# A change to a kernel

A Trainium2 kernel in raw Bass. Each change is traced through the code before it is run; then its result is given, and at the end why.

## The inputs

From the reference program:

~~~python
D_MODEL = 1024
BATCH = 1
SEQ = 256
DEPTH = 1
N_MIXERS = 4
EPS = 1e-6
CONV_WIDTH = 31
HGRN_EXPAND = 128
HGRN_HEADS = D_MODEL // HGRN_EXPAND
HGRN_CHUNK = 64
POOL_WINDOWS = (2, 4, 8, 16)
POOL_GROUPS = len(POOL_WINDOWS)
POOL_DIM = D_MODEL // POOL_GROUPS
SB_HEADS = 16
SB_HEAD_DIM = D_MODEL // SB_HEADS
SB_BLOCK = 128
MOE_GROUPS = 4
MOE_EXPERTS_PER_GROUP = 8
MOE_EXPERTS = MOE_GROUPS * MOE_EXPERTS_PER_GROUP
MOE_TOP_K = 2
MOE_HIDDEN = D_MODEL // 2
MOE_BLOCK = 128
DEPTH_2 = 2
N_A = DEPTH_2 // 2
N_B = DEPTH_2 - N_A
H_A = 16
NOPE_A = 64
ROPE_A = 32
V_A = 64
Q_LORA = 768
KV_LORA = 256
WIDTH_A = H_A * V_A
QBLOCK = 128
H_B = 16
HD_B = 64
WIDTH_B = H_B * HD_B
MOBA_BLOCK = 256
MOBA_TOPK = 3
QCHUNK = 8
THETA = 10000.0
LN_EPS = 1e-5
RMS_EPS = 1e-6
ALPHA = (2 * DEPTH_2) ** 0.25
BETA = (8 * DEPTH_2) ** (-0.25)
_drawn_inputs = setup_inputs
def setup_inputs(seed=0):
    out = dict(first_inputs(seed))
    for name, value in second_inputs(seed + 1).items():
        if name != "x":
            out[name + "_2"] = value
    return out
def setup_inputs(seed=0):
    import zlib
    import numpy as np
    out = dict(_drawn_inputs(seed))
    spreads = {}
    factors = {'ada_b': 3.007,
     'norm_mix_g': 5.403,
     'conv_b_in': 8.0,
     'conv_b_dw': 7.356,
     'conv_ln_g': 4.909,
     'conv_ln_b': 6.692,
     'moe_b_rg': 8.0,
     'moe_b_re': 8.0,
     'mla_q_norm_2': 8.0,
     'mla_kv_norm_2': 8.0}
    for name, (base, spread) in spreads.items():
        noise = np.random.default_rng([zlib.crc32(name.encode()), seed]).standard_normal(out[name].shape)
        drawn = base * np.exp(spread * noise) if base else spread * noise
        out[name] = __import__('jax').numpy.asarray(drawn.astype(out[name].dtype))
    for name, factor in factors.items():
        out[name] = (out[name] * factor).astype(out[name].dtype)
    return out
~~~

## The kernel

This version passes the check below. Parts that the changes do not touch are left out, as marked.

~~~python
from contextlib import ExitStack
import numpy as np
import concourse.bass as bass
from concourse import mybir
ALU = mybir.AluOpType
ACT = mybir.ActivationFunctionType
F32 = mybir.dt.float32
I32 = mybir.dt.int32
AX = mybir.AxisListType
P = 128
T = 256
NT = T // P
D = 1024
KD = D // P
TAPS = 31
EXPERTS = 32
# ... lines 17 to 19 left out
KF = HIDDEN // P
SLOTS_A = 2 * T
WIN = 64
# ... lines 23 to 28 left out
HEADS = 16
NOPE, ROPE = 64, 32
QK = NOPE + ROPE
HD = 64
KQ = 768 // P
KKV = 256 // P
SCALE_A = QK ** -0.5
SCALE_B = HD ** -0.5
SLOT = 4096
RING = 9
RING_C = 7
BODY = 3
LOOPS = EXPERTS // BODY
# ... lines 42 to 47 stand in the diff
R_IOTA2 = P + SLOTS_A
R_COLS = 2 * P + SLOTS_A
A_MASK, A_COS, A_SIN = 0, T, 2 * T
A_COLS = 3 * T
B_COS, B_SIN, B_ROT = 0, T, 2 * T
B_COLS = 2 * T + P
LOT0 = [("ada_b", 48), ("conv_b_in", 16), ("norm_mix_g", 8), ("norm_ffn_g", 8), ("final_g", 8),
# ... lines 55 to 66 left out
def two_blocks(nc, A, out):
    with ExitStack() as ctx:
        def sb(name, shape, dt=F32):
            return ctx.enter_context(nc.sbuf_tensor(name, shape, dt))
        sems = {}
        def sem(name):
            if name not in sems:
                sems[name] = ctx.enter_context(nc.semaphore(name))
            return sems[name]
        R0 = RING * SLOT
        R = R0 + KD * T
# ... lines 78 to 84 left out
        ps = [ctx.enter_context(nc.psum_tensor(f"bank{i}", [P, 512], F32)) for i in range(8)]
# ... lines 86 to 94 left out
        xT = area(R0, KD, T)
# ... lines 96 to 122 left out
        qh = area(RING_C * SLOT, HEADS, T)
        kh = area((RING_C + 1) * SLOT, HEADS, T)
        cq = area(R, KQ + KKV, T)
        gate = area(R + 2048, KD, T)
# ... lines 127 to 129 left out
        raw = area(R + 6144, 4, 2 * T)
        prob = area(R + 8192, 4, 3 * P)
        prob_t = area(R + 9728, 4, 3 * P)
        ac = arena[:, R + 11264:R + 11264 + A_COLS]
# ... lines 134 to 139 left out
        kb = area(RING_C * SLOT + 2048, KD, T)
# ... lines 141 to 145 left out
        def slot(s, k=KD, n=512):
            return arena[:, s * SLOT:s * SLOT + k * n].rearrange("p (k n) -> p k n", k=k)
        use, fills, reads = {}, [0] * 8, [0] * 8
        def plan(name, b, readers=1, counted=1):
            use[name] = (b, fills[b], reads[b], reads[b] + readers)
            fills[b] += counted
            reads[b] += readers
# ... lines 153 to 176 left out
        for j in range(KD):
            plan(("gather", j), j % 4)
        BEFORE_EXPERTS = list(reads)
        for n in range(4):
            plan(("acc", n), 4 + n, readers=2, counted=0)
        plan("ms3", 7)
        for j in range(KQ + KKV):
            plan(("cq", j), j % 4)
# ... lines 185 to 199 stand in the diff
                    for j in range(KD):
                        plan(("raw", n, j), j % 4)
# ... lines 202 to 209 stand in the diff
                if 0 <= i - 2 < HEADS:
                    plan(("pt", layer, i - 2), 2 + i % 2)
                if 0 <= i - 3 and (i - 3) % 2 == 0:
                    plan(("o", layer, (i - 3) // 2), 4 + (i - 3) // 2 % 2)
            for j in range(KD):
                plan(("proj2", layer, j), j % 4)
            plan(("mean2", layer), 6, readers=0)
            plan(("var2", layer), 7)
# ... lines 218 to 220 left out
        def may_fill(pe, name):
            b, _, before, _ = use[name]
            if before:
                pe.wait_ge(sem(f"bank{b}_read"), before)
            return ps[b]
        def filled(eng, name):
            b, n, _, _ = use[name]
            eng.wait_ge(sem(f"bank{b}_full"), n + 1)
            return ps[b]
        def full(name):
            return sem(f"bank{use[name][0]}_full")
        def read(name):
            return sem(f"bank{use[name][0]}_read")
        def moved(eng, name):
            b, _, _, after = use[name]
            eng.wait_ge(sem(f"bank{b}_read"), after)
        def cols(w, lo, n, k=KD):
            return w[:, lo:lo + n].rearrange("(k p) n -> p k n", p=P)
        chunks = []
        def chunk(name, s, parts, last):
            chunks.append((name, s, parts, last))
# ... lines 242 to 245 left out
        for i, (kind, n) in enumerate(order):
# ... lines 247 to 253 left out
            else:
                chunk((kind, n), s, [(slot(s), cols(A["conv_w_out"][0], 512 * n, 512))], ("proj1", 4 * n + 3))
        CHUNKS_A = len(chunks)
        assert CHUNKS_A % RING == 0
        def next_c():
            return (RING_C - 1 + len(chunks) - CHUNKS_A) % RING_C
        mw = A["mla_w_in_2"][0]
        for n in range(2):
            s = next_c()
# ... lines 263 to 274 stand in the diff
        for kind, w in (("kv", A["moba_w_kv_2"]), ("in", A["moba_w_in_2"][0])):
            for n in range(4):
                s = next_c()
# ... lines 278 to 284 stand in the diff
            chunk(("wo", 1, n), s, [(slot(s), cols(A["moba_w_o_2"][0], 512 * n, 512))], ("proj2", 1, 4 * n + 3))
        landed, place, count = {}, {}, [0] * RING
        for i, (name, s, parts, _) in enumerate(chunks):
            if i == CHUNKS_A:
                EXPERT_BASE = list(count)
                for e in range(EXPERTS):
                    for m in range(3):
# ... lines 292 to 294 left out
        def arrived(eng, name):
            eng.wait_ge(sem(f"slot{place[name]}"), landed[name])
            return place[name]
# ... lines 298 to 300 left out
        GU_BANK, Y_BANK, T_BANK = ps[0], ps[1], ps[2]
        ACC = ps[4:8]
# ... lines 303 to 311 left out
        def _(sp):
            sp.dma_start(x_tok, A["x"][0].rearrange("(t p) n -> p t n", p=P)).then_inc(sem("x_in"), 16)
            sp.wait_ge(sem("rows_in"), 16 * (len(LOT0) + len(LOT1) + 2))
            def load(i):
                _, s, parts, _ = chunks[i]
                for dst, src in parts:
                    sp.dma_start(dst, src).then_inc(sem(f"slot{s}"), 16)
# ... lines 319 to 370 left out
        def _(pool):
# ... lines 372 to 374 left out
            for j in range(KD):
                for w in range(PE_TAPS):
                    if made >= DIAGS:
                        pool.wait_ge(sem("diag_used"), made - DIAGS + 1)
                    pool.tensor_scalar(diag[:, made % DIAGS, :], ident, col("dw", w * KD + j), 0.0,
                                       ALU.mult, ALU.add).then_inc(sem("diag_ready"), 1)
# ... lines 381 to 388 left out
            def window(e, r, b, ready):
                place = e if r == 0 else e + (4 + EXPERTS * r)
                ranks = small[:, P * r:P * (r + 1)].rearrange("p (q e) -> p q e", q=2 * NT)
                pool.tensor_copy(own[:, b, :].unsqueeze(2), ranks[:, :, bass.ds(e, 1)]).then_inc(sem("own_ready"), 1)
                pool.wait_ge(sem("own_ready"), e + 1 if r == 0 else e * 3 + (EXPERTS + r))
                at = pool.value_load(table[0:1, bass.ds(place, 1)], min_val=0, max_val=SLOTS_A)
                pool.tensor_copy(xw[b], xg[:, :, bass.ds(at, WIN)])
                for t in range(NT):
                    ins = pool.tensor_scalar(weighted[b][:, t, :], rc[:, R_IOTA2:R_IOTA2 + P], own[:, b, t:t + 1],
                                             own[:, b, NT + t:NT + t + 1], ALU.is_equal, ALU.mult)
                ins.then_inc(ready, 1)
# ... lines 400 to 407 left out
            with pool.If(overflow(pool)):
                pool.wait_ge(sem("combined"), 1)
                with pool.Fori(0, EXPERTS) as e:
                    for r in range(1, 4):
                        pool.wait_ge(sem("over_done"), e * 3 + r)
                        window(e, r, 0, sem("over_window"))
# ... lines 414 to 423 stand in the diff
                b = n % 4
                pool.tensor_scalar(prob[:, b, 0:P], prob[:, b, 0:P], srec[:, b, 0:1], 0.0, ALU.mult, ALU.add)
                pool.tensor_scalar(prob[:, b, P:3 * P], prob[:, b, P:3 * P], srec[:, b, 1:2], 0.0,
                                   ALU.mult, ALU.add).then_inc(sem("probs_ready"), 1)
            for i in range(HEADS):
                scale_probs(i)
# ... lines 430 to 438 left out
        def _(act):
# ... lines 440 to 444 left out
            act.dma_start(consts[:, :], A["k_base"]).then_inc(sem("consts_in"), 16)
            for lot, names in ((0, LOT0), (1, LOT1)):
                at = 0
                for name, n in names:
                    act.dma_start(rows[at:at + n, lot, :], rows_of(name)).then_inc(sem("rows_in"), 16)
# ... lines 450 to 454 left out
            act.dma_start(brow[:, 0:GROUPS], A["moe_b_rg"]).then_inc(sem("router_in"), 16)
            act.dma_start(brow[:, GROUPS:GROUPS + EXPERTS], A["moe_b_re"]).then_inc(sem("router_in"), 16)
            def norm_std(name, n, eps):
                bank = filled(act, name)
                to = std if name in ("ms1", "var1", "ms2") else std2
# ... lines 460 to 527 left out
            for j in range(0, KD, 2):
                bank = filled(act, ("gather", j))
                act.activation(xg[:, j, 0:SLOTS_A], bank[:, :], ACT.Copy).then_inc(read(("gather", j)), 1)
            def silu(full_sem, n, done):
                act.wait_ge(full_sem, n)
                act.activation(silu_g, GU_BANK[WIN:2 * WIN, :], ACT.Silu).then_inc(done, 1)
            def move_turned(full_sem, n, b, done):
                act.wait_ge(full_sem, n)
                act.activation(turned_e[b], T_BANK[:, :], ACT.Copy).then_inc(done, 1)
# ... lines 537 to 551 left out
            act.dma_start(ac, A["k_mla"]).then_inc(sem("mla_in"), 16)
            act.dma_start(wrope, cols(mw, D, ROPE)).then_inc(sem("wrope_in"), 16)
            for j in range(KD):
                moved(act, ("acc", j // 2))
                act.activation(sq2[:, j, :], xT[:, j, :], ACT.Square).then_inc(sem("squared3"), 1)
            norm_std("ms3", D, eps6)
            for j in range(KQ + KKV):
                moved(act, ("cq", j))
                act.activation(sq2[:, j, :], cq[:, j, :], ACT.Square).then_inc(sem("squared5"), 1)
            norm_std("msq", KQ * P, eps6)
            act.wait_ge(sem("rstd_ready"), 5)
# ... lines 563 to 590 stand in the diff
                        act.activation(prob[:, b, 0:P], prob[:, b, 0:P], ACT.Exp, bias=smin[:, b, 0:1],
                                       scale=-1.0, accum_out=ssum[:, b, 0:1]).then_inc(sem("exp_done"), 1)
                        act.activation(prob[:, b, P:3 * P], prob[:, b, P:3 * P], ACT.Exp, bias=smin[:, b, 1:2],
                                       scale=-1.0, accum_out=ssum[:, b, 1:2]).then_inc(sem("exp_done"), 1)
                    if i >= 2:
                        n = i - 2
                        name = ("pt", layer, n)
                        bank = filled(act, name)
                        if n >= 4:
                            filled(act, ("o", layer, (n - 4) // 2))
                        act.activation(prob_t[:, n % 4, :], bank[:, 0:3 * P], ACT.Copy).then_inc(read(name), 1)
            def out_norm(layer):
                for j in range(KD):
                    act.wait_ge(sem("centred2"), KD * layer + j + 1)
                    act.activation(sq2[:, j, :], xT[:, j, :], ACT.Square).then_inc(sem("squared4"), 1)
                norm_std(("var2", layer), D, eps5)
                for j in range(KD):
                    act.wait_ge(sem("normed2"), KD * layer + j + 1)
                    to = final if layer else xT
                    act.activation(to[:, j, :], xT[:, j, :], ACT.Identity, bias=col("ln_b_2", KD * layer + j)) \
                        .then_inc(sem("layer_ready"), 1)
            attention(0)
            out_norm(0)
            act.dma_start(bc, A["k_moba"]).then_inc(sem("moba_in"), 16)
            for n in range(2):
                for j in range(KD):
                    name = ("raw", n, j)
                    bank = filled(act, name)
# ... lines 619 to 626 stand in the diff
                    else:
                        act.activation(v[:, w // 2, (w % 2) * 512:(w % 2 + 1) * 512], bank[:, :], ACT.Copy) \
                            .then_inc(read(name), 1)
            attention(1)
            out_norm(1)
            for t in range(NT):
                name = ("out", t, 1)
                bank = filled(act, name)
                act.activation(out_tok[:, t, 512:D], bank[:, :], ACT.Copy).then_inc(sem(f"out_ready{t}"), 1)
        @block.tensor
        def _(pe):
# ... lines 638 to 640 left out
            for j in range(KD):
                bank = may_fill(pe, ("x", j))
                for t in range(NT):
                    mm = pe.transpose(bank[:, t * P:(t + 1) * P], x_tok[:, t, j * P:(j + 1) * P], ident)
                mm.then_inc(full(("x", j)), 1)
            pe.wait_ge(sem("rows_in"), 16 * (len(LOT0) + len(LOT1) + 2))
            bank = may_fill(pe, "par")
            for lot, n, at in ((0, LOT0_ROWS, 0), (1, LOT1_ROWS, LOT0_ROWS), (2, DW_ROWS, COL["dw"]),
                               (3, DW_ROWS, COL["dw"] + DW_ROWS)):
                mm = pe.transpose(bank[:, at:at + n], rows[0:n, lot, :], ident[0:n, 0:n])
            mm.then_inc(full("par"), 1)
            def total(name, src, tiles, ready):
                bank = may_fill(pe, name)
                for k in range(tiles):
                    ready(k)
                    mm = pe.matmul(bank[:, 0:T], ones, src[:, k, :], start=(k == 0), stop=(k == tiles - 1))
                mm.then_inc(full(name), 1)
            def project(name, w, lo, m, rhs, k0=0, n=T, at=0, part=0, tiles=KD, done=True, ready=None):
                bank = ps[use[name][0]]
                for k in range(tiles):
                    if ready:
                        ready(k)
                    mm = pe.matmul(bank[part:part + m, at:at + n], w[:, k, lo:lo + m], rhs[:, k0 + k, :],
                                   start=(k == 0), stop=(k == tiles - 1))
                if done:
                    mm.then_inc(full(name), 1)
            total("ms1", sq, KD, lambda k: pe.wait_ge(sem("squared0"), k + 1))
            def ada(g):
                pe.wait_ge(sem("c_ready"), 1)
                bank = may_fill(pe, ("ada", g))
                for i in range(4):
                    w = slot(arrived(pe, ("ada", 4 * g + i)))
                    for k in range(KD):
                        for c in range(4):
                            mm = pe.matmul(bank[32 * c:32 * c + 32, i * P:(i + 1) * P], cact[:, k, :],
                                           w[:, k, c * P:(c + 1) * P], start=(k == 0), stop=(k == KD - 1),
                                           skip_group_check=True)
                mm.then_inc(full(("ada", g)), 1)
            def ada_columns(g):
                bank = may_fill(pe, ("mod", g))
                moved(pe, ("ada", g))
                for i in range(4):
                    mm = pe.transpose(bank[:, i * P:(i + 1) * P], ada_rows[:, i * P:(i + 1) * P], ident)
# ... lines 684 to 686 left out
            def glu(j):
                w = slot(arrived(pe, ("glu", j // 2)))
                may_fill(pe, ("glu_a", j))
                project(("glu_a", j), w, (j % 2) * P, P, h,
                        ready=(lambda k: pe.wait_ge(sem("h_ready"), k + 1)) if j == 0 else None)
                may_fill(pe, ("glu_g", j))
                project(("glu_g", j), w, 256 + (j % 2) * P, P, h)
            def convolve(j):
# ... lines 695 to 697 left out
                for w in range(PE_TAPS):
                    made = j * PE_TAPS + w
                    pe.wait_ge(sem("diag_ready"), made + 1)
                    mm = pe.matmul(bank[:, (j % 2) * T:(j % 2 + 1) * T], diag[:, made % DIAGS, :],
# ... lines 702 to 762 left out
            def gate_up(b, wu, wg):
                for k in range(KD):
                    for half, w in ((0, wu), (1, wg)):
                        mm = pe.matmul(GU_BANK[half * WIN:(half + 1) * WIN, :], xw[b][:, k, :], w[:, k, :],
                                       start=(k == 0), stop=(k == KD - 1), skip_group_check=True)
                return mm
            def turn(b):
                for t in range(NT):
                    lo = KF * WIN + t * P
                    pe.transpose(T_BANK[:, lo:lo + P], weighted[b][:, t, :], ident)
                for f in range(KF):
                    mm = pe.transpose(T_BANK[:, f * WIN:(f + 1) * WIN], hid[:, f * P:(f + 1) * P],
                                      ident[0:WIN, 0:WIN])
                return mm
            def down(b, w):
                for f in range(KF):
                    for half in range(2):
                        mm = pe.matmul(Y_BANK[half * WIN:(half + 1) * WIN, :], hid_t[b][:, f, :],
                                       w[:, f, half * 512:(half + 1) * 512], start=(f == 0), stop=(f == KF - 1),
                                       skip_group_check=True)
                return mm
            def combine(b):
                for j in range(4):
                    for half in range(2):
                        rows_ = slice(half * WIN, (half + 1) * WIN)
                        mm = pe.matmul(ACC[2 * half + j // 2][:, (j % 2) * T:(j % 2 + 1) * T],
# ... lines 789 to 822 left out
            with pe.If(overflow(pe)):
                with pe.Fori(0, EXPERTS) as e:
                    pe.wait_ge(sem("over_in"), e * 48 + 48)
                    for r in range(3):
                        n = e * 3 + (r + 1)
                        pe.wait_ge(sem("over_window"), n)
                        gate_up(0, slot(1), slot(0)).then_inc(sem("over_gate_up"), 1)
                        pe.wait_ge(sem("over_hidden"), n)
                        turn(0).then_inc(sem("over_turned"), 1)
                        pe.wait_ge(sem("over_turned_moved"), n)
                        down(0, slot(2, KF, D)).then_inc(sem("over_down"), 1)
# ... lines 834 to 836 left out
            for n in range(2):
                w = slot(arrived(pe, ("cq", n)))
                for j in range(4 * n, 4 * n + 4):
                    may_fill(pe, ("cq", j))
                    project(("cq", j), w, (j % 4) * P, P, xT,
                            ready=(lambda k: pe.wait_ge(sem("x_normed"), k + 1)) if j == 0 else None)
            total("msq", sq2, KQ, lambda k: pe.wait_ge(sem("squared5"), k + 1))
            bank = may_fill(pe, "mskv")
            for k in range(KKV):
                pe.wait_ge(sem("squared5"), KQ + k + 1)
                mm = pe.matmul(bank[:, 0:T], ones, sq2[:, KQ + k, :], start=(k == 0), stop=(k == KKV - 1))
            mm.then_inc(full("mskv"), 1)
# ... lines 849 to 859 stand in the diff
                for n in range(2):
                    name = ("v1", t, n)
                    bank = may_fill(pe, name)
                    for k in range(KKV):
                        pe.wait_ge(sem("latent_ready"), KQ + k + 1)
# ... lines 865 to 883 stand in the diff
                        name = ("s", layer, i)
                        bank = may_fill(pe, name)
                        q, k = q_of(i), k_of(i)
# ... lines 887 to 892 stand in the diff
                        bank = may_fill(pe, name)
                        pe.wait_ge(sem("probs_ready"), HEADS * layer + n + 1)
                        for c in range(3):
                            mm = pe.transpose(bank[:, c * P:(c + 1) * P], prob[:, n % 4, c * P:(c + 1) * P], ident)
                        mm.then_inc(full(name), 1)
                    if i >= 3:
                        n = i - 3
                        name = ("o", layer, n // 2)
                        at = HD * (n % 2)
                        bank = may_fill(pe, name) if n % 2 == 0 else ps[use[name][0]]
                        moved(pe, ("pt", layer, n))
                        pe.matmul(bank[at:at + HD, 0:T], v[:, 0, n * HD:(n + 1) * HD], prob_t[:, n % 4, 0:T],
                                  start=True, stop=False, skip_group_check=True)
                        mm = pe.matmul(bank[at:at + HD, P:T], v[:, 1, n * HD:(n + 1) * HD],
                                       prob_t[:, n % 4, T:3 * P], start=False, stop=True, skip_group_check=True)
                        if n % 2:
                            mm.then_inc(full(name), 1)
            def out_layer(layer):
                for n in range(2):
                    w = slot(arrived(pe, ("wo", layer, n)))
                    for j in range(4 * n, 4 * n + 4):
                        may_fill(pe, ("proj2", layer, j))
                        project(("proj2", layer, j), w, (j % 4) * P, P, o,
                                ready=(lambda k: moved(pe, ("o", layer, k))) if j == 0 else None)
                total(("mean2", layer), xT, KD, lambda k: moved(pe, ("proj2", layer, k)))
                total(("var2", layer), sq2, KD, lambda k: pe.wait_ge(sem("squared4"), KD * layer + k + 1))
# ... lines 919 to 932 stand in the diff
                bank = may_fill(pe, name)
                moved(pe, ("raw", n, j))
                pe.matmul(bank[:, 0:T], bc[:, B_ROT:B_ROT + P], raw_b[:, j, :], start=True, stop=True) \
                    .then_inc(full(name), 1)
            for n, kind in enumerate(("kv", "in")):
                for j in range(KD):
# ... lines 939 to 941 left out
                    project(("raw", n, j), w, (j % 4) * P, P, xT,
                            ready=(lambda k: pe.wait_ge(sem("layer_ready"), k + 1)) if n == j == 0 else None)
# ... lines 944 to 948 left out
                if n == 0:
                    ws = [slot(arrived(pe, (kind, 2))), slot(arrived(pe, (kind, 3)))]
                    for t in range(NT):
                        for half in range(2):
                            name = ("v2", t, half)
                            bank = may_fill(pe, name)
                            for k in range(KD):
                                mm = pe.matmul(bank[:, :], xT[:, k, t * P:(t + 1) * P], ws[half][:, k, :],
# ... lines 957 to 967 stand in the diff
                        for n in range(2):
# ... lines 969 to 975 stand in the diff
                    name = ("out", t, half)
                    bank = may_fill(pe, name)
                    for j in range(4):
                        pe.wait_ge(sem("layer_ready"), KD + 4 * half + j + 1)
                        mm = pe.transpose(bank[:, j * P:(j + 1) * P], final[:, 4 * half + j, t * P:(t + 1) * P], ident)
                    mm.then_inc(full(name), 1)
        @block.vector
        def _(dve):
            steps = [0]
            def then(ins):
                steps[0] += 1
                ins.then_inc(sem("vector_step"), 1)
                dve.wait_ge(sem("vector_step"), steps[0])
# ... lines 989 to 1000 left out
            for j in range(KD):
                bank = filled(dve, ("x", j))
                dve.tensor_copy(xT[:, j, :], bank[:, 0:T]).then_inc(read(("x", j)), 1)
            bank = filled(dve, "par")
            dve.tensor_copy(par[:, :], bank[:, 0:PAR]).then_inc(read("par"), 1)
# ... lines 1006 to 1034 left out
            def tap(pair, first_tap, last_tap):
                bank = ps[use[("conv", pair)][0]]
                for w in range(first_tap, last_tap):
                    for c in range(2):
# ... lines 1039 to 1044 left out
                        done = sem("conv_done") if w == taps - 1 else sem("tap_done")
                        to = bank[:, c * T:(c + 1) * T]
# ... lines 1047 to 1181 left out
            for r in range(1, 4):
                lo = EXPERTS + 4 + EXPERTS * (r - 1)
# ... lines 1184 to 1211 left out
            for j in range(KD):
                bank = ACC[j // 2]
                dve.scalar_tensor_tensor(out=xT[:, j, :], in0=bank[:, (j % 2) * T:(j % 2 + 1) * T],
                                         scalar=mod[:, 40 + j:41 + j], in1=xT[:, j, :],
                                         op0=ALU.mult, op1=ALU.add).then_inc(read(("acc", j // 2)), 1)
            rstd = rstd_of("ms3")
            for j in range(KD):
                moved(dve, ("acc", j // 2))
                dve.scalar_tensor_tensor(out=xT[:, j, :], in0=xT[:, j, :], scalar=col("final_g", j), in1=rstd,
                                         op0=ALU.mult, op1=ALU.mult).then_inc(sem("x_normed"), 1)
            for j in range(KQ + KKV):
                bank = filled(dve, ("cq", j))
                dve.tensor_copy(cq[:, j, :], bank[:, 0:T]).then_inc(read(("cq", j)), 1)
            rq = rstd_of("msq")
            for j in range(KQ):
                moved(dve, ("cq", j))
                dve.scalar_tensor_tensor(out=cq[:, j, :], in0=cq[:, j, :], scalar=col("mla_q_norm_2", j), in1=rq,
                                         op0=ALU.mult, op1=ALU.mult).then_inc(sem("latent_ready"), 1)
            rkv = rstd_of("mskv")
            for j in range(KKV):
                moved(dve, ("cq", KQ + j))
                dve.scalar_tensor_tensor(out=cq[:, KQ + j, :], in0=cq[:, KQ + j, :],
                                         scalar=col("mla_kv_norm_2", j), in1=rkv,
                                         op0=ALU.mult, op1=ALU.mult).then_inc(sem("latent_ready"), 1)
            swap = [(i + ROPE // 2) % ROPE for i in range(ROPE)]
            cosA = ac[NOPE:QK, A_COS:A_COS + T]
            sinA = ac[NOPE:QK, A_SIN:A_SIN + T]
            dve.wait_ge(sem("mla_in"), 16)
            moved(dve, "krope")
            k_raw, k_turn = raw[NOPE:QK, 3, 0:T], raw[NOPE:QK, 3, T:2 * T]
            then(dve.stream_shuffle(k_turn, k_raw, swap))
            then(dve.tensor_tensor(k_turn, k_turn, sinA, ALU.mult))
            then(dve.tensor_tensor(k_raw, k_raw, cosA, ALU.mult))
            dve.tensor_tensor(k_raw, k_raw, k_turn, ALU.add).then_inc(sem("krope_ready"), 1)
            for t in range(NT):
# ... lines 1247 to 1267 stand in the diff
                    if i < HEADS:
                        b = i % 4
                        name = ("s", layer, i)
                        bank = filled(dve, name)
                        if i >= 4:
                            filled(dve, ("pt", layer, i - 4))
                        dve.tensor_tensor_reduce(out=prob[:, b, 0:P], in0=bank[:, 0:P], in1=mask[:, P:T],
                                                 scale=-scale, scalar=3e38, op0=ALU.add, op1=ALU.min,
                                                 accum_out=smin[:, b, 0:1]).then_inc(sem("scores_part"), 1)
                        dve.wait_ge(sem("scores_part"), HEADS * layer + i + 1)
                        dve.tensor_tensor_reduce(out=prob[:, b, P:3 * P], in0=bank[:, P:3 * P], in1=mask,
                                                 scale=-scale, scalar=3e38, op0=ALU.add, op1=ALU.min,
                                                 accum_out=smin[:, b, 1:2]).then_inc(read(name), 1)
                    if 1 <= i <= HEADS:
                        b = (i - 1) % 4
                        dve.wait_ge(sem("exp_done"), 2 * (HEADS * layer + i))
                        dve.reciprocal(srec[:, b, :], ssum[:, b, :]).then_inc(sem("sum_inverse"), 1)
                    if i >= 5 and (i - 5) % 2 == 0 and (i - 5) // 2 < HEADS // 2:
                        merge(layer, (i - 5) // 2)
# ... lines 1287 to 1292 stand in the diff
                    name = ("proj2", layer, j)
                    bank = filled(dve, name)
                    dve.scalar_tensor_tensor(out=xT[:, j, :], in0=xT[:, j, :], scalar=ALPHA, in1=bank[:, 0:T],
                                             op0=ALU.mult, op1=ALU.add).then_inc(read(name), 1)
                name = ("mean2", layer)
                bank = filled(dve, name)
                for j in range(KD):
                    dve.scalar_tensor_tensor(out=xT[:, j, :], in0=bank[:, 0:T], scalar=-1.0 / D, in1=xT[:, j, :],
                                             op0=ALU.mult, op1=ALU.add).then_inc(sem("centred2"), 1)
                dve.wait_ge(sem("centred2"), KD * (layer + 1))
                rs = rstd_of(("var2", layer))
                for j in range(KD):
                    dve.scalar_tensor_tensor(out=xT[:, j, :], in0=xT[:, j, :], scalar=col("ln_g_2", KD * layer + j),
                                             in1=rs, op0=ALU.mult, op1=ALU.mult).then_inc(sem("normed2"), 1)
# ... lines 1307 to 1309 left out
            for n in range(2):
                for j in range(KD):
                    name = ("rot", n, j)
                    bank = filled(dve, name)
                    dve.tensor_tensor(turned[:, j, :], bank[:, 0:T], bc[:, B_SIN:B_SIN + T], ALU.mult) \
                        .then_inc(read(name), 1)
                    moved(dve, name)
                    dve.wait_ge(sem("raw_cos"), KD * n + j + 1)
                    to = qb if n else kb
# ... lines 1319 to 1331 left out
def shape_constants():
# ... lines 1333 to 1337 left out
    mask = np.concatenate([np.zeros((P, P)), np.where(i[None, :] <= i[:, None], 0.0, -BIG)], 1)
    def tables(dim):
        inv = np.float32(10000.0) ** (-np.arange(0, dim, 2, dtype=np.float32) / np.float32(dim))
        ang = np.arange(T, dtype=np.float32)[None, :] * inv.astype(np.float32)[:, None]
        ang = np.concatenate([ang, ang], 0)
        return np.cos(ang), np.sin(ang)
    cos, sin = tables(ROPE)
# ... lines 1345 to 1352 stand in the diff
        if m % HD < HD // 2:
            rot[m + HD // 2, m] = -1.0
        else:
            rot[m - HD // 2, m] = 1.0
    moba = np.concatenate([np.tile(cos, (2, 1)), np.tile(sin, (2, 1)), rot], 1)
    return {"k_base": base, "k_route": route, "k_mla": mla, "k_moba": moba}
def kernel(**inputs):
# ... lines 1360 to 1362 left out
    arrays, A = {}, {}
# ... lines 1364 to 1366 left out
    for name, a in given.items():
        arrays[f"in_{name}"] = a
        A[name] = nc.dram_tensor(f"in_{name}", a.shape, mybir.dt.from_np(a.dtype), kind="ExternalInput").ap()
# ... lines 1370 to 1373 left out
~~~

## The check

Each version is built for the chip and then run in the instruction-level simulator with its race detector on. The run must end, and the outputs must be finite and agree with the reference within bounds. A version can fail by a data race, a semaphore race, a deadlock, NaN or inf, wrong values, a read of memory that it has not written, or a refusal by the build. The simulator fills memory that was never written with NaN and refuses most reads of bytes that still belong to an earlier tile.

## Change 1, to the kernel above

~~~diff
--- before.py
+++ after.py
@@ -42,6 +42,7 @@
 PEELED = EXPERTS - LOOPS * BODY
 PE_TAPS = 7
 DIAGS = 8
+GATES_AT = 13
 C_IDENT, C_ONES = 0, P
 R_STRICT, R_IOTA = 0, P
 R_IOTA32 = R_IOTA
@@ -185,15 +186,16 @@
         plan("msq", 7)
         plan("mskv", 6)
         plan("krope", 4)
-        for j in range(KD):
-            plan(("gate1", j), j % 4)
+        for j in range(KD // 2):
+            plan(("gate", 0, j), j % 4)
         for t in range(NT):
             for n in range(2):
                 plan(("v1", t, n), 2 * t + n)
-        for p in range(HEADS // 2):
-            plan(("kn", p), p % 4)
-        for p in range(HEADS // 2):
-            plan(("q", p), p % 4)
+        for g in range(HEADS // 4):
+            plan(("kn", g), g % 4, readers=2)
+        for g in range(HEADS // 4):
+            plan(("qn", g), g % 2, readers=2)
+            plan(("qr", g), 2 + g % 2)
         for layer in (0, 1):
             if layer:
                 for n in range(2):
@@ -202,8 +204,10 @@
                         if j:
                             plan(("rot", n, j - 1), 4 + (j - 1) % 2)
                     plan(("rot", n, KD - 1), 4 + (KD - 1) % 2)
-                    for w in range(KD if n else 4):
-                        plan(("gate2", w) if n else ("v2", w // 2, w % 2), w % 4)
+                    for w in range(4):
+                        plan(("gate", 1, w) if n else ("v2", w // 2, w % 2), w % 4)
+            for half in range(2):
+                plan(("gates", layer, half), 6 + half)
             for i in range(HEADS + 3):
                 if i < HEADS:
                     plan(("s", layer, i), i % 2)
@@ -263,12 +267,13 @@
             chunk(("cq", n), s, [(slot(s), cols(mw, 512 * n, 512))], ("cq", 4 * n + 3))
         for n in range(2):
             s = next_c()
-            chunk(("gate1", n), s, [(slot(s), cols(mw, D + ROPE + 512 * n, 512))], ("gate1", 4 * n + 3))
+            chunk(("gate", 0, n), s, [(slot(s), cols(mw, D + ROPE + 512 * n, 512))],
+                  ("gates", 0, 1) if n else ("gate", 0, 3))
         s = next_c()
-        chunk("ukv", s, [(slot(s, KKV, 2048), cols(A["mla_w_ukv_2"][0], 0, 2048))], ("kn", HEADS // 2 - 1))
+        chunk("ukv", s, [(slot(s, KKV, 2048), cols(A["mla_w_ukv_2"][0], 0, 2048))], ("kn", HEADS // 4 - 1))
         for n in range(4):
             s = next_c()
-            chunk(("uq", n), s, [(slot(s, KQ, 384), cols(A["mla_w_uq_2"][0], 384 * n, 384))], ("q", 2 * n + 1))
+            chunk(("uq", n), s, [(slot(s, KQ, 384), cols(A["mla_w_uq_2"][0], 384 * n, 384))], ("qr", n))
         for n in range(2):
             s = next_c()
             chunk(("wo", 0, n), s, [(slot(s), cols(A["mla_w_o_2"][0], 512 * n, 512))], ("proj2", 0, 4 * n + 3))
@@ -278,7 +283,7 @@
                 if n < 2:
                     last = ("raw", int(kind == "in"), 4 * n + 3)
                 else:
-                    last = ("v2", 1, n - 2) if kind == "kv" else ("gate2", 4 * n - 5)
+                    last = ("v2", 1, n - 2) if kind == "kv" else ("gate", 1, 3) if n == 2 else ("gates", 1, 1)
                 chunk((kind, n), s, [(slot(s), cols(w, 512 * n, 512))], last)
         for n in range(2):
             s = next_c()
@@ -414,10 +419,9 @@
             pool.wait_ge(sem("krope_ready"), 1)
             src = raw[NOPE:QK, 3, 0:T].unsqueeze(1).broadcast_to((ROPE, HEADS, T))
             pool.tensor_copy(kh[NOPE:QK, :, :], src).then_inc(sem("krope_spread"), 1)
-            cosA = ac[NOPE:QK, A_COS:A_COS + T].unsqueeze(1).broadcast_to((ROPE, 2, T))
-            for p in range(HEADS // 2):
-                pool.wait_ge(sem("q_shuffled"), p + 1)
-                pool.tensor_tensor(qh[NOPE:QK, 2 * p:2 * p + 2, :], qh[NOPE:QK, 2 * p:2 * p + 2, :], cosA,
+            for g in range(HEADS // 4):
+                pool.wait_ge(sem("q_shuffled"), g + 1)
+                pool.tensor_tensor(raw[:, g % 2, 0:T], raw[:, g % 2, 0:T], ac[:, A_COS:A_COS + T],
                                    ALU.mult).then_inc(sem("q_cos"), 1)
             def scale_probs(n):
                 pool.wait_ge(sem("sum_inverse"), n + 1)
@@ -563,28 +567,37 @@
             norm_std("mskv", KKV * P, eps6)
             bank = filled(act, "krope")
             act.activation(raw[NOPE:QK, 3, 0:T], bank[NOPE:QK, 0:T], ACT.Copy).then_inc(read("krope"), 1)
-            for j in range(KD):
-                name = ("gate1", j)
+            for j in range(KD // 2):
+                name = ("gate", 0, j)
                 bank = filled(act, name)
                 act.activation(gate[:, j, :], bank[:, 0:T], ACT.Silu).then_inc(read(name), 1)
             for t in range(NT):
                 name = ("v1", t, 0)
                 bank = filled(act, name)
                 act.activation(v[:, t, 0:512], bank[:, :], ACT.Copy).then_inc(read(name), 1)
-            for p in range(HEADS // 2):
-                if p % 2:
-                    continue
-                name = ("kn", p)
+            for g in range(HEADS // 4):
+                name = ("kn", g)
                 bank = filled(act, name)
-                act.activation(kh[0:NOPE, 2 * p:2 * p + 2, :], bank[0:NOPE, :].rearrange("p (h n) -> p h n", h=2),
+                act.activation(kh[0:NOPE, 4 * g:4 * g + 4:2, :], bank[0:NOPE, :].rearrange("p (h n) -> p h n", h=2),
                                ACT.Copy).then_inc(read(name), 1)
-            for p in range(HEADS // 2):
-                name = ("q", p)
+            for g in range(HEADS // 4):
+                name = ("qn", g)
                 bank = filled(act, name)
-                act.activation(qh[0:QK, 2 * p:2 * p + 2, :], bank[0:QK, :].rearrange("p (h n) -> p h n", h=2),
+                act.activation(qh[0:NOPE, 4 * g:4 * g + 4:2, :], bank[0:NOPE, :].rearrange("p (h n) -> p h n", h=2),
                                ACT.Copy).then_inc(read(name), 1)
+                name = ("qr", g)
+                bank = filled(act, name)
+                if g >= 2:
+                    act.wait_ge(sem("q_ready"), g - 1)
+                act.activation(raw[:, g % 2, 0:T], bank[:, 0:T], ACT.Copy).then_inc(read(name), 1)
             def attention(layer):
                 for i in range(HEADS + 2):
+                    if i == GATES_AT:
+                        for half in range(2):
+                            name = ("gates", layer, half)
+                            bank = filled(act, name)
+                            to = gate[:, 4 + 2 * half:6 + 2 * half, :].rearrange("p j n -> p (j n)")
+                            act.activation(to, bank[:, :], ACT.Silu).then_inc(read(name), 1)
                     if i < HEADS:
                         b = i % 4
                         moved(act, ("s", layer, i))
@@ -619,8 +632,8 @@
                     if n:
                         act.wait_ge(sem("turned"), j + 1)
                     act.activation(raw_b[:, j, :], bank[:, 0:T], ACT.Copy).then_inc(read(name), 1)
-                for w in range(KD if n else 4):
-                    name = ("gate2", w) if n else ("v2", w // 2, w % 2)
+                for w in range(4):
+                    name = ("gate", 1, w) if n else ("v2", w // 2, w % 2)
                     bank = filled(act, name)
                     if n:
                         act.activation(gate[:, w, :], bank[:, 0:T], ACT.Silu).then_inc(read(name), 1)
@@ -849,11 +862,10 @@
             pe.wait_ge(sem("wrope_in"), 16)
             may_fill(pe, "krope")
             project("krope", wrope, 0, ROPE, xT, part=NOPE)
-            for n in range(2):
-                w = slot(arrived(pe, ("gate1", n)))
-                for j in range(4 * n, 4 * n + 4):
-                    may_fill(pe, ("gate1", j))
-                    project(("gate1", j), w, (j % 4) * P, P, xT)
+            w = slot(arrived(pe, ("gate", 0, 0)))
+            for j in range(4):
+                may_fill(pe, ("gate", 0, j))
+                project(("gate", 0, j), w, j * P, P, xT)
             w = slot(arrived(pe, "ukv"), KKV, 2048)
             wv = w.rearrange("p k (h c) -> p k h c", c=P)
             for t in range(NT):
@@ -865,19 +877,37 @@
                         mm = pe.matmul(bank[:, :].rearrange("p (h c) -> p h c", c=HD), cq[:, KQ + k, t * P:(t + 1) * P], wv[:, k, 8 * n:8 * n + 8, NOPE:P],
                                        start=(k == 0), stop=(k == KKV - 1))
                     mm.then_inc(full(name), 1)
-            for p in range(HEADS // 2):
-                name = ("kn", p)
-                may_fill(pe, name)
-                for half in range(2):
-                    project(name, w, (2 * p + half) * P, NOPE, cq, k0=KQ, at=half * T, tiles=KKV, done=half == 1)
-            for n in range(4):
-                w = slot(arrived(pe, ("uq", n)), KQ, 384)
-                for p in (2 * n, 2 * n + 1):
-                    name = ("q", p)
-                    may_fill(pe, name)
-                    for half in range(2):
-                        project(name, w, ((2 * p + half) % 4) * QK, QK, cq, at=half * T, tiles=KQ, done=half == 1)
-            def attention(layer, q_of, k_of, ready):
+            def pairs(name, w, heads, lo, rhs, k0, tiles):
+                bank = may_fill(pe, name)
+                for c in range(2):
+                    for k in range(tiles):
+                        for half in range(2):
+                            mm = pe.matmul(bank[half * NOPE:(half + 1) * NOPE, c * T:(c + 1) * T],
+                                           w[:, k, heads + 2 * c + half, lo:lo + NOPE], rhs[:, k0 + k, :],
+                                           start=(k == 0), stop=(k == tiles - 1), skip_group_check=True)
+                mm.then_inc(full(name), 1)
+            for g in range(HEADS // 4):
+                pairs(("kn", g), wv, 4 * g, 0, cq, KQ, KKV)
+            for g in range(HEADS // 4):
+                w = slot(arrived(pe, ("uq", g)), KQ, 384).rearrange("p k (h c) -> p k h c", c=QK)
+                pairs(("qn", g), w, 0, 0, cq, 0, KQ)
+                name = ("qr", g)
+                bank = may_fill(pe, name)
+                for k in range(KQ):
+                    for c in range(4):
+                        mm = pe.matmul(bank[ROPE * c:ROPE * (c + 1), 0:T], w[:, k, c, NOPE:QK], cq[:, k, :],
+                                       start=(k == 0), stop=(k == KQ - 1), skip_group_check=True)
+                mm.then_inc(full(name), 1)
+            def more_gates(layer, w, i):
+                tile = i // 3
+                name = ("gates", layer, tile // 2)
+                bank = may_fill(pe, name) if i % 6 == 0 else ps[use[name][0]]
+                for k in range(3 * (i % 3), min(3 * (i % 3) + 3, KD)):
+                    mm = pe.matmul(bank[:, (tile % 2) * T:(tile % 2 + 1) * T], w[:, k, tile * P:(tile + 1) * P],
+                                   xT[:, k, :], start=(k == 0), stop=(k == KD - 1), skip_group_check=True)
+                if i % 6 == 5:
+                    mm.then_inc(full(name), 1)
+            def attention(layer, q_of, k_of, ready, w):
                 for i in range(HEADS + 3):
                     if i < HEADS:
                         ready(i)
@@ -887,6 +917,8 @@
                         pe.matmul(bank[:, 0:P], q[:, 0:P], k[:, 0:P], start=True, stop=True)
                         pe.matmul(bank[:, P:3 * P], q[:, P:T], k[:, 0:T], start=True, stop=True) \
                             .then_inc(full(name), 1)
+                    if i < 12:
+                        more_gates(layer, w, i)
                     if 0 <= i - 2 < HEADS:
                         n = i - 2
                         name = ("pt", layer, n)
@@ -919,14 +951,16 @@
             def ready_a(i):
                 if i == 0:
                     pe.wait_ge(sem("krope_spread"), 1)
-                    for p in range(HEADS // 2 - 4, HEADS // 2):
-                        moved(pe, ("kn", p))
+                    for g in range(HEADS // 4):
+                        moved(pe, ("kn", g))
                     pe.wait_ge(sem("mla_in"), 16)
                     for t in range(NT):
                         for n in range(2):
                             moved(pe, ("v1", t, n))
-                pe.wait_ge(sem("q_ready"), i // 2 + 1)
-            attention(0, lambda i: qh[0:QK, i, :], lambda i: kh[0:QK, i, :], ready_a)
+                moved(pe, ("qn", i // 4))
+                pe.wait_ge(sem("q_ready"), i // 4 + 1)
+            attention(0, lambda i: qh[0:QK, i, :], lambda i: kh[0:QK, i, :], ready_a,
+                      slot(arrived(pe, ("gate", 0, 1))))
             out_layer(0)
             def rotate(n, j):
                 name = ("rot", n, j)
@@ -957,11 +991,10 @@
                                                start=(k == 0), stop=(k == KD - 1))
                             mm.then_inc(full(name), 1)
                 else:
-                    for j in range(KD):
-                        if j % 4 == 0:
-                            w = slot(arrived(pe, (kind, 2 + j // 4)))
-                        may_fill(pe, ("gate2", j))
-                        project(("gate2", j), w, (j % 4) * P, P, xT)
+                    w = slot(arrived(pe, (kind, 2)))
+                    for j in range(4):
+                        may_fill(pe, ("gate", 1, j))
+                        project(("gate", 1, j), w, j * P, P, xT)
             def ready_b(i):
                 if i == 0:
                     for t in range(NT):
@@ -969,7 +1002,8 @@
                             moved(pe, ("v2", t, n))
                 pe.wait_ge(sem("turned"), KD + i // 2 + 1)
             attention(1, lambda i: qb[HD * (i % 2):HD * (i % 2) + HD, i // 2, :],
-                      lambda i: kb[HD * (i % 2):HD * (i % 2) + HD, i // 2, :], ready_b)
+                      lambda i: kb[HD * (i % 2):HD * (i % 2) + HD, i // 2, :], ready_b,
+                      slot(arrived(pe, ("in", 3))))
             out_layer(1)
             for t in range(NT):
                 for half in range(2):
@@ -1247,21 +1281,26 @@
                 name = ("v1", t, 1)
                 bank = filled(dve, name)
                 dve.tensor_copy(v[:, t, 512:D], bank[:, :]).then_inc(read(name), 1)
-            for p in range(1, HEADS // 2, 2):
-                name = ("kn", p)
+            for g in range(HEADS // 4):
+                name = ("kn", g)
                 bank = filled(dve, name)
-                dve.tensor_copy(kh[0:NOPE, 2 * p:2 * p + 2, :], bank[0:NOPE, :].rearrange("p (h n) -> p h n", h=2)) \
-                    .then_inc(read(name), 1)
-            sin2 = sinA.unsqueeze(1).broadcast_to((ROPE, 2, T))
-            for p in range(HEADS // 2):
-                moved(dve, ("q", p))
-                turn = raw[NOPE:QK, p % 2, :].rearrange("p (h n) -> p h n", h=2)
-                q = qh[NOPE:QK, 2 * p:2 * p + 2, :]
+                dve.tensor_copy(kh[0:NOPE, 4 * g + 1:4 * g + 4:2, :],
+                                bank[NOPE:2 * NOPE, :].rearrange("p (h n) -> p h n", h=2)).then_inc(read(name), 1)
+            for g in range(HEADS // 4):
+                name = ("qn", g)
+                bank = filled(dve, name)
+                dve.tensor_copy(qh[0:NOPE, 4 * g + 1:4 * g + 4:2, :],
+                                bank[NOPE:2 * NOPE, :].rearrange("p (h n) -> p h n", h=2)).then_inc(read(name), 1)
+                moved(dve, ("qr", g))
+                q, turn = raw[:, g % 2, 0:T], raw[:, g % 2, T:2 * T]
                 dve.stream_shuffle(turn, q, swap).then_inc(sem("q_shuffled"), 1)
-                dve.wait_ge(sem("q_shuffled"), p + 1)
-                then(dve.tensor_tensor(turn, turn, sin2, ALU.mult))
-                dve.wait_ge(sem("q_cos"), p + 1)
-                dve.tensor_tensor(q, q, turn, ALU.add).then_inc(sem("q_ready"), 1)
+                dve.wait_ge(sem("q_shuffled"), g + 1)
+                then(dve.tensor_tensor(turn, turn, ac[:, A_SIN:A_SIN + T], ALU.mult))
+                dve.wait_ge(sem("q_cos"), g + 1)
+                for c in range(4):
+                    part = slice(ROPE * c, ROPE * (c + 1))
+                    ins = dve.tensor_tensor(qh[NOPE:QK, 4 * g + c, :], q[part], turn[part], ALU.add)
+                ins.then_inc(sem("q_ready"), 1)
             mask = ac[:, A_MASK:A_MASK + T]
             def attention(layer, scale):
                 for i in range(HEADS + 4):
@@ -1287,6 +1326,7 @@
             def merge(layer, p):
                 name = ("o", layer, p)
                 bank = filled(dve, name)
+                moved(dve, ("gate", layer, p) if p < 4 else ("gates", layer, (p - 4) // 2))
                 dve.tensor_tensor(o[:, p, :], bank[:, 0:T], gate[:, p, :], ALU.mult).then_inc(read(name), 1)
             def out_norm(layer):
                 for j in range(KD):
@@ -1345,8 +1385,8 @@
     sign = np.where(np.arange(ROPE) < ROPE // 2, -1.0, 1.0)[:, None]
     mla = np.zeros((P, A_COLS))
     mla[:, 0:T] = mask
-    mla[NOPE:QK, A_COS:A_COS + T] = cos
-    mla[NOPE:QK, A_SIN:A_SIN + T] = sin * sign
+    mla[:, A_COS:A_COS + T] = np.tile(cos, (P // ROPE, 1))
+    mla[:, A_SIN:A_SIN + T] = np.tile(sin * sign, (P // ROPE, 1))
     cos, sin = tables(HD)
     rot = np.zeros((P, P))
     for m in range(P):
~~~

### Trace

1. Hunks in order.
- `GATES_AT = 13`.
- Plans: `("gate",0,j)` j<4, banks 0-3; `("kn",g)` bank g, readers=2; `("qn",g)` bank g%2, readers=2; `("qr",g)` bank 2+g%2.
- Plans: `("gate",1,w)` w<4; `("gates",layer,half)` banks 6, 7.
- Chunks: renamed; last users `("gates",l,1)`, `("gate",l,3)`, `("kn",3)`, `("qr",n)`.
- Pool: cosine on `raw[:, g%2, 0:T]`, 128 partitions, four trips.
- ACT: four gates; even heads from `bank[0:NOPE]`; `qr` copied to `raw`; Silu of `gates` at i=13.
- PE: `pairs`, `qr` in four column tiles, `more_gates` in attention, new waits in `ready_a`.
- DVE: odd heads from `bank[64:128]`; rope on 128 partitions; `merge` waits on the gate.
- Constants: cos and sin tiled four times.

2. Layout of `pairs`. `wv` is [128,2,16,128]; head `4g+2c+half` lands at partitions `64*half`, columns `c*256`. ACT reads partitions 0-63, c=0,1, into `kh[0:64, 4g:4g+4:2]`: heads 4g, 4g+2. DVE reads 64-127 into `4g+1:4g+4:2`: heads 4g+1, 4g+3. For g=3 these are 12, 14 and 13, 15. For `qn`, `w` is [128,6,4,96] and holds heads 4g..4g+3 at local index 0..3. The indices agree.

3. Written-bits. Does a `start` clear an open group? The Trainium skill, PSUM — Partial Sum Buffer, states that a first matmul clears bits, not data, over the bank on the quadrants it writes. In `pairs` the halves use quadrants 0-1 and 2-3, and c=1 starts after c=0 has run all its k. In `qr`, c owns quadrant c. In `more_gates`, i=0,1,2 run k=0-2, 3-5, 6-7 of tile 0 into bank 6, columns 0:256. i=3 starts tile 1 at 256:512 after tile 0 has stopped, and i=5 signals. i=6..11 repeat this in bank 7. The interleaved `s`, `pt` and `o` use banks 0-5. No group loses its bits.

4. Two readers of one bank. `kn` and `qn` are read by ACT (`bank[0:NOPE, :]`) and DVE (`bank[NOPE:2*NOPE, :]`), each after only `filled(...)`. Nothing orders the two reads. The same page says two engines collide on one bank × quadrant, reads included, while different quadrants of one bank ran clean. ACT touches quadrants 0-1 and DVE quadrants 2-3, so by that rule there is no collision. Whether the detector tracks the quadrant or the whole bank, the Trainium skill does not say.

5. Read counts. Take r as the bank 0 count before `kn0`. `kn0` ends at r+2, `qn0` at r+4, `qn2` at r+6. Can `moved(pe, ("qn",0))`, a wait for r+4, be met by increments of `qn2`? `may_fill(("qn",2))` itself waits for r+4 before that fill, so both readers of `qn0` come first. The same holds for `qn0` against `kn0`. On bank 2, `kn2` ends at +2, `qr0` at +3 and `qr2` at +4, each fill gated by `before`. Each value has one set of increments.

6. The `raw[:, g%2]` ring. ACT writes `0:T` after `filled`. DVE waits `moved(("qr",g))`, shuffles into `T:2T` and increments `q_shuffled`. Pool waits g+1, scales `0:T` in place and increments `q_cos`. DVE waits `q_cos` ≥ g+1, adds, and increments `q_ready` on the fourth add. At g=2 ACT overwrites slot 0 after `act.wait_ge(sem("q_ready"), g - 1)`, which is 1. At g=3 it waits for 2, the end of g=1. What orders the DVE shuffle at g=2 over `turn` of g=0? `moved(("qr",2))` follows ACT's copy, which follows `q_ready` ≥ 1. The key rope sits in `raw[.., 3, ..]`, a different slot. The ring is closed.

7. Operand partitions. The add takes `q[part]` and `turn[part]`, both starting at 32c, and writes partitions 64-95, so the two SBUF inputs share a start. The shuffle now spans 128 partitions with a 32-entry `swap`. The Trainium skill, VectorE: DVE Perf Modes, describes the shuffle as a 32-way permute, which fits one head per quadrant, and the tables repeat every 32 rows. `cosA` at rows 64-95 equals the old values. The odd-head copies move 64 partitions from 64 to 0, both quadrant starts. The Trainium skill does not say whether the builder limits such a move for `tensor_copy`.

8. PE waits before scores. Head i needs nope rows from ACT (even i) or DVE (odd i), covered by `moved(pe, ("qn", i//4))`, and rope rows, covered by `q_ready` ≥ i//4+1. For i=15 that is 4, the total. Keys are covered by `moved` on `kn` 0..3 and `krope_spread`. The old ACT copy of `qh[0:QK]` carried the wait `moved(dve, ("q",p))`, and it is replaced by `moved(dve, ("qr",g))`.

9. Attention order and deadlock. ACT at i=13 waits for bank 6 full (PE i=5) and bank 7 full (PE i=11). PE i=11 needs `s` reads and `probs_ready` for n ≤ 9, which rest on ACT and DVE trips below 13. `merge(p)` runs at DVE i=5+2p: p=4,5 at i=13,15 wait on `gates` half 0, and p=6,7 at i=17,19 on half 1. ACT reaches i=13 after i=12, which needs `s12` read (DVE i=12), `pt10`, and `o` pair 3, filled at PE i=10. None needs merge 4. `o` pair 6 at PE i=15 waits on merge 4, already free. Tile t uses columns `t*P` of the second gate chunk, gate j=4+t, matching `gate[:, 4+2*half:6+2*half]`. There is no cycle.

10. Banks 6 and 7 with `mean2` at `readers=0`. Layer 0: `gates(0,0)` waits for the `mskv` reads, and `mean2` waits for the ACT read of `gates(0,0)`. Layer 1: `gates(1,0)` has `before` equal to that same count, so what orders its write after the DVE reads of `mean2`? Those reads increment `centred2`. ACT's squares, `var2`, `normed2` and `layer_ready` follow, and PE waits `layer_ready` at `n == j == 0`. `xT` is rewritten only after `filled(("proj2",..))`, later on PE than `more_gates`. The layer 1 Silu over `gate[:, 4:8]` follows `layer_ready` too, hence all layer 0 merges.

11. Ring of 7 slots. Chunk indices in phase C: cq 0,1; gate 2,3; ukv 4; uq 5-8; wo 9,10; kv 11-14; in 15-18; wo 19,20. Index m shares a slot with m+7. Gate 3, now held until `gates(0,1)`, is followed by 10, `("wo",0,1)`, needed only after attention. uq2 (7) follows cq0, uq3 (8) follows cq1, and wo 9 follows gate 2, released at `("gate",0,3)`. Chunk 18 follows 11 and has no successor; 19 and 20 follow kv chunks. From chunk 7 on, the loads gate in PE order, except for chunk 10, which waits on `("gates",0,1)` ahead of chunk 11's `("kn",3)`. The lines where SP waits on `last` are left out.

12. Weighing. The written-bits, counts, `raw` ring and gate order each close on a printed line; the weight ring closes but for the SP lines left out. The riskiest new access is the unordered ACT and DVE read of the `kn` and `qn` banks, closed by the split `bank[0:NOPE, :]` against `bank[NOPE:2 * NOPE, :]`. Next are the cross-quadrant DVE moves, which only a builder refusal could stop. The forecast is a pass.

Verdict before the run: it passes the check (chance of passing: 72 in 100).

### Result

The version failed with a data race.

~~~text
RaceCondition: Serialization hazard (Pool instruction with Q7 core 0 reading SBUF partitions 64-79 then Pool instruction with Q7 core 4 reading SBUF partitions 64-79): the earlier instruction is Pool instruction #192 and engine Pool is only synchronized with Pool instructions through #191 when the current instruction issues; two Q7 cores both reading, or both writing, the same 16 SBUF partitions at the same time can corrupt data and hang the Pool engine (seen on trn2 hardware). Make the Pool engine wait for the earlier instruction's completion before it issues the current one.
Earlier instruction:
I-649 :  PL TensorCopy wait:S[krope_ready]>=1 out=[dt.float32@arena_set+3375104:[[52224, 32], [1, 4096]]] in=[dt.float32@arena_set+3388928:[[52224, 32], [0, 16], [1, 256]]]  update:S[krope_spread]++1
Current instruction:
I-651 :  PL TensorTensor wait:S[q_shuffled]>=1 out=[dt.float32@arena_set+45056:[[52224, 128], [1, 256]]] in=[dt.float32@arena_set+45056:[[52224, 128], [1, 256]], dt.float32@arena_set+50432:[[52224, 128], [1, 256]]] op=AluOpType.mult  update:S[q_cos]++1
~~~

## Trying a fix

No step of the trace compared the partitions of consecutive Pool instructions. Earlier is I-649, #192, the `kh[NOPE:QK, :, :]` copy: its input spans 32 partitions from 64, so Q7 core 0 reads 64-79. Current is I-651, the first cosine multiply. The change moved its operands from `qh[NOPE:QK, ...]`, start 64, to `raw[:, g % 2, 0:T]`, start 0 and 128 partitions, so core 4 reads 64-79. Its wait, `q_shuffled` ≥ 1, comes from a DVE shuffle that never waits for the copy, so Pool is known finished only through #191. A repair can make Pool wait for the copy's own completion, the single increment of `krope_spread`. Before the loop one wait serves all four trips. Later trips and `scale_probs` keep start 0, so their cores match.

~~~diff
--- before.py
+++ after.py
@@ -420,4 +420,5 @@
             src = raw[NOPE:QK, 3, 0:T].unsqueeze(1).broadcast_to((ROPE, HEADS, T))
             pool.tensor_copy(kh[NOPE:QK, :, :], src).then_inc(sem("krope_spread"), 1)
+            pool.wait_ge(sem("krope_spread"), 1)
             for g in range(HEADS // 4):
                 pool.wait_ge(sem("q_shuffled"), g + 1)
~~~

The wait puts #192 behind Pool before I-651 issues, so core 0 has finished partitions 64-79 when core 4 starts. The copy needs only `krope_ready`, which DVE raises before its query shuffles, so no cycle forms, and `krope_spread` keeps its one increment for PE. No space or count changes. What remains is a fault hidden behind this stop, in the query adds, the attention gates or the shared bank reads; the trace found none, which favours a pass. Chance of passing: 84 in 100.

The patched version passed the check.

The run confirms that the stop at I-651 is gone and that no second fault hid behind it in this check; the patched version was not run on a chip. The one wait cures the fault. It gives up only the overlap of the `kh[NOPE:QK, :, :]` copy with the first cosine multiply, and keeps every part of the change. The printed code shows no other place to mend.

## Why change 1 failed

The rule that decides the case is the one in the message: two Q7 cores must not both read, or both write, the same 16 partitions at once. The bytes may differ, since only the partitions matter. The cores are counted from the operand's start partition.

Before the change the copy and the multiply both started at `NOPE`, so each core kept its own partitions.

The message reports corruption and hangs seen on trn2; for this kernel neither was tried.

The trace in hindsight. Step 6 stopped short at "Pool waits g+1, scales `0:T` in place and increments `q_cos`." It followed the multiply's data across engines and ended "The ring is closed", but never looked at the previous Pool instruction, the `krope_spread` copy. It set that data aside with "The key rope sits in `raw[.., 3, ..]`, a different slot", as if disjoint bytes removed any hazard. Step 12 repeated the miss: it listed the `raw` ring among the items that close and ranked the ACT and DVE bank reads riskiest, with no word on the order of the two Pool instructions.

The hunk showed the cue: the multiply went from partitions `NOPE:QK` to all 128, directly behind a copy on `NOPE:QK`. Step 1 noted "128 partitions", and no step compared that range with the copy's.

The ACT and DVE reads ranked riskiest in step 12 remain in the patched version, which passed the check; that settles nothing about the chip.

To carry over. When a change alters the partition range of a Pool compute instruction, compare it with the Pool compute instructions before and after it, reads with reads and writes with writes. If two ranges overlap but start at different partitions, so that two cores share 16 partitions, look for something that makes Pool wait for the earlier one's completion before it issues the later one. It may be a wait on the earlier one's own semaphore or on another engine's that follows from it. It is needed even where both only read and the bytes differ.
